# Expert FFN kernel: ordering of the input-transpose counter between ScalarE, VectorE and TensorE, and the staging views for x

A Trainium2 kernel in Tile, reviewed for correctness before it was run.

## The reference

~~~python
import numpy as np
def setup_inputs():
    n_experts, capacity, hidden, expert_hidden = 8, 256, 512, 2048
    return {
        "x": np.random.randn(n_experts, capacity, hidden).astype(np.float32),
        "w1": np.random.randn(n_experts, hidden, expert_hidden).astype(np.float32),
        "w2": np.random.randn(n_experts, expert_hidden, hidden).astype(np.float32),
        "b1": np.random.randn(n_experts, expert_hidden).astype(np.float32),
        "b2": np.random.randn(n_experts, hidden).astype(np.float32),
    }
def reference(x: np.ndarray, w1: np.ndarray, w2: np.ndarray,
              b1: np.ndarray, b2: np.ndarray) -> np.ndarray:
    h = np.matmul(x, w1) + b1[:, np.newaxis, :]
    h = np.maximum(h, 0)
    return (np.matmul(h, w2) + b2[:, np.newaxis, :]).astype(np.float32)
import numpy as _np_drawn
_drawn = setup_inputs
def setup_inputs():
    _np_drawn.random.seed(5911908)
    return _drawn()
~~~

## The kernel before

This version failed with a semaphore race:

~~~text
SemaphoreRace: DVE (I-459) increments semaphore 123:xT_full from 2 to 3 and is not ordered after PE (I-513)'s wait for it >= 2, which can be met by Activation (I-155) (incremented it to 1), Activation (I-157) (incremented it to 2) and also by Activation (I-155) (incremented it to 1) and this update: on hardware the wait may pass after either.
~~~

~~~python
from contextlib import ExitStack
import concourse.bass as bass
import concourse.tile as tile
from concourse import bass_utils, mybir
from concourse._compat import with_exitstack
@with_exitstack
def kernel_body(
    ctx: ExitStack,
    tc: tile.TileContext,
    x: bass.AP,
    w1: bass.AP,
    w2: bass.AP,
    b1: bass.AP,
    b2: bass.AP,
    out: bass.AP,
):
    nc = tc.nc
    fp32 = mybir.dt.float32
    fp16 = mybir.dt.float16
    relu_of = mybir.ActivationFunctionType.Relu
    E, T, H = x.shape
    M = w1.shape[2]
    P = 128
    nTB = T // P
    nKC = H // P
    nJ = M // P
    B = 32
    nB = P // B
    LAG = 3
    NW = 3
    NX = 4
    NH = LAG + 1
    NPH = 4
    GROUPS = {0: 4, 4: 2}
    GROUP_OF = {f + i: (f, n) for f, n in GROUPS.items() for i in range(n)}
    FIRST = {0: 1, 1: 1, 2: 2, 4: 4}
    X_OF = {f + i: (f, n, i) for f, n in FIRST.items() for i in range(n)}
    CUT = {E - 2: nJ // 2, E - 1: 11 * nJ // 16}
    nQ = 2
    QJ = nJ // nQ
    ENDS = nTB * nQ
    def sb(name, shape, dt=fp16):
        return nc.alloc_sbuf_tensor(name, shape, dt).ap()
    w1_f = sb("w1sb", [P, NW * nKC * M + nJ])
    w1_sb = w1_f[:, 0 : NW * nKC * M].rearrange("p (n kc m) -> p n kc m", n=NW, kc=nKC)
    w2_sb = sb("w2sb", [P, NW, nJ, H])
    hT = sb("hTsb", [P, NH, nJ, T])
    xT = sb("xTsb", [P, NX, nKC, T])
    x16 = {f: sb(f"x16_{f}", [P, n * nTB, H]) for f, n in FIRST.items()}
    grouped = {f: sb(f"outg{f}", [P, n * nTB, H], fp32) for f, n in GROUPS.items()}
    pair = [sb(f"pair{i}", [P, nTB, H], fp32) for i in range(2)]
    b2_sb = sb("b2sb", [1, E * H])
    b1_rows = sb("b1rows", [E * nB, M // nB], fp32)
    b1T = sb("b1T", [P, nJ * B + nB - 1], fp32)
    ident = sb("ident", [P, P])
    ones1 = sb("ones1", [1, P])
    steps = hT[:, NH - 1, 0 : B * B // T, :].rearrange("p a (n c) -> p (a n) c", c=B)
    steps_turned = hT[:, NH - 1, B * B // T : 2 * B * B // T, :].rearrange(
        "p a (n c) -> p (a n) c", c=B)
    ph = [nc.alloc_psum_tensor(f"ph{i}", [P, 512], fp32).ap() for i in range(NPH)]
    po = nc.alloc_psum_tensor("po", [P, 2, nTB, 512], fp32).ap()
    def sem(name):
        return nc.alloc_semaphore(name)
    s_x = sem("s_x")
    s_w1 = [sem(f"s_w1_{i}") for i in range(NW)]
    s_w2 = {(e, h): sem(f"s_w2_{e}_{h}") for e in range(E) for h in range(2 if e in CUT else 1)}
    s_out = {e: sem(f"s_out{e}") for e in (0, 4, E - 2)}
    memsets = sem("memsets")
    turned_steps = sem("turned_steps")
    made_ident = sem("made_ident")
    halves = sem("halves")
    pt_full = sem("pt_full")
    b1T_full = sem("b1T_full")
    xT_full = sem("xT_full")
    w1_in = sem("w1_in")
    w2_in = sem("w2_in")
    ph_full = sem("ph_full")
    ph_free = sem("ph_free")
    po_full = sem("po_full")
    po_free_a = sem("po_free_a")
    po_free_d = sem("po_free_d")
    def rows_of(e):
        return P // GROUP_OF[e][1] if e in GROUP_OF else P
    def x_rows(e):
        return FIRST[X_OF[e][0]] * nTB
    def relu(e, j):
        rows = rows_of(e)
        R = x_rows(e)
        to, columns = hT[:, e % NH, j, :], ph[j % NPH][:, 0:T]
        if T // rows > R:
            m = T // rows // R
            to = to.rearrange("p (m r i) -> p m r i", m=m, r=R)
            columns = columns.rearrange("p (r i m) -> p m r i", r=R, m=m)
        else:
            m = R // (T // rows)
            to = to.rearrange("p (r i m) -> p r i m", m=m, i=rows // m)
            columns = columns.rearrange("p (m r i) -> p r i m", m=m, i=rows // m)
        at = j * B + e * nB + nB - 1
        return nc.scalar.activation(
            out=to, in_=columns, func=relu_of, bias=b1T[:, at : at + 1], scale=1.0)
    def result(e):
        if e in GROUP_OF:
            first, n = GROUP_OF[e]
            return grouped[first], (e - first) * (P // n), P // n, n
        return pair[e - (E - 2)], 0, P, 1
    def evict(e, lo, hi, k, copy):
        t, at, rows, split = result(e)
        return copy(
            out=t.rearrange("p (tb s) h -> p tb s h", s=split)[at : at + rows, lo:hi, k, :],
            in_=po[k * rows : (k + 1) * rows, e % 2, lo:hi, 0:H])
    def scalar_from(e):
        return 0 if e in GROUP_OF else nTB // 2
    def out_of(first, n):
        return out[first : first + n].rearrange("e (p r) h -> (e p) r h", r=n * nTB)
    x32 = {e: pair[e] for e in range(2)}
    x32[2] = grouped[0][:, 0 : FIRST[2] * nTB, :]
    def w1_of(e):
        return w1[e].rearrange("(p kc) m -> p kc m", kc=nKC)
    def x_of(first):
        n = FIRST[first]
        return x[first : first + n].rearrange("e (p r) h -> (e p) r h", r=n * nTB)
    def run_sync():
        s = nc.sync
        for step in range(E + LAG):
            if step < E:
                s.wait_ge(s_w1[step % NW], 16 * (step // NW + 1 + (step % NW == 1)))
                s.sem_inc(w1_in, 1)
            if step >= LAG:
                e = step - LAG
                for h in range(2):
                    if (e, h) in s_w2:
                        s.wait_ge(s_w2[e, h], 16)
                    s.sem_inc(w2_in, nQ // 2)
                    if e == E - 1 and h == 0:
                        s.wait_ge(po_free_a, E)
                        s.wait_ge(po_free_d, E)
                        s.dma_start(out=out_of(E - 2, 1), in_=pair[0]).then_inc(s_out[E - 2], 16)
    def run_gpsimd():
        g = nc.gpsimd
        def load_w1(e):
            if e >= NW:
                g.wait_ge(ph_full, nJ * (e - NW + 1))
            g.dma_start(out=w1_sb[:, e % NW], in_=w1_of(e)).then_inc(s_w1[e % NW], 16)
        def load_w2(e):
            if e >= NW:
                g.wait_ge(po_full, ENDS * (e - NW + 1))
            src = w2[e].rearrange("(p j) h -> p j h", j=nJ)
            cuts = (0, CUT[e], nJ) if e in CUT else (0, nJ)
            for h, (lo, hi) in enumerate(zip(cuts, cuts[1:])):
                g.dma_start(
                    out=w2_sb[:, e % NW, lo:hi], in_=src[:, lo:hi]).then_inc(s_w2[e, h], 16)
        load_w1(0)
        g.dma_start(
            out=b2_sb, in_=b2.rearrange("e h -> (e h)").rearrange("(o f) -> o f", o=1),
        ).then_inc(s_w1[1], 16)
        g.memset(steps, 0.0).then_inc(memsets, 1)
        g.memset(ident, 0.0).then_inc(memsets, 1)
        g.memset(ones1, 1.0).then_inc(memsets, 1)
        g.wait_ge(memsets, 1)
        g.memset(steps.rearrange("p n c -> p (n c)")[:, :: B + 1], 1.0).then_inc(memsets, 1)
        for step in range(1, E + LAG):
            if step < E:
                if step in FIRST and step > 1:
                    g.dma_start(out=x16[step], in_=x_of(step)).then_inc(s_x, 16)
                load_w1(step)
            if step == NW - 1:
                tc.wait_critical_data_deps()
            if step >= LAG:
                load_w2(step - LAG)
        g.wait_ge(s_w2[E - 1, 0], 16)
        for first in sorted(GROUPS, reverse=True):
            done = 1 + first + GROUPS[first]
            g.wait_ge(po_free_a, done)
            g.dma_start(out=out_of(first, GROUPS[first]), in_=grouped[first]).then_inc(
                s_out[first], 16)
    def run_scalar():
        a = nc.scalar
        for e in range(2):
            a.copy(out=x16[e], in_=x32[e]).then_inc(halves, 1)
        a.wait_ge(turned_steps, 1)
        marks = {0: (ph_free, NPH), 1: (po_free_a, 1), nB - 1: (made_ident, 1)}
        for b in range(nB):
            part = slice(b * B, (b + 1) * B)
            ins = a.copy(out=ident[part, part], in_=steps_turned[part, :, 0])
            if b in marks:
                ins.then_inc(*marks[b])
        for e in range(2):
            a.wait_ge(pt_full, e + 1)
            a.copy(
                out=xT[:, e],
                in_=ph[2 + e].bitcast(fp16).rearrange("p (kc t) -> p kc t", kc=nKC),
            ).then_inc(xT_full, 1)
        a.wait_ge(b1T_full, 1)
        for step in range(E + LAG):
            if step < E:
                for j in range(nJ):
                    a.wait_ge(ph_full, nJ * step + j + 1)
                    relu(step, j).then_inc(ph_free, 1)
            if step >= LAG:
                e = step - LAG
                a.wait_ge(po_full, ENDS * (e + 1))
                for k in range(result(e)[3]):
                    ins = evict(e, scalar_from(e), nTB, k, a.copy)
                ins.then_inc(po_free_a, 1)
    def run_vector():
        v = nc.vector
        v.wait_ge(memsets, 4)
        v.transpose(out=steps_turned, in_=steps).then_inc(turned_steps, 1)
        for b in range(nB):
            ins = v.transpose(
                out=b1T[b * B : (b + 1) * B, nB - 1 - b : nB - 1 - b + nJ * B],
                in_=b1_rows.rearrange("r (i j) -> r j i", j=nJ))
            if b == 0:
                ins.then_inc(po_free_d, 1 + len(GROUP_OF))
        ins.then_inc(b1T_full, 1)
        def turn(e):
            first, n, at = X_OF[e]
            R, wide = n * nTB, P // n
            if at == 0:
                v.wait_ge(s_x, 16 if first == 2 else 32)
            if e >= NX:
                v.wait_ge(ph_full, nJ * (e - NX + 1))
            to = xT[:, e % NX].rearrange("p kc (r i) -> p kc r i", r=R)
            for half in range(wide // B):
                p0 = at * wide + half * B
                for b in range(nB):
                    src = x16[first][p0 : p0 + B, :, b * (H // nB) : (b + 1) * (H // nB)]
                    ins = v.transpose(
                        out=to[b * B : (b + 1) * B, :, :, half * B : (half + 1) * B],
                        in_=src.rearrange("p r (i kc) -> p kc r i", kc=nKC))
            ins.then_inc(xT_full, 1)
        turn(2)
        turn(3)
        for e in range(E):
            if e + NX < E:
                turn(e + NX)
            if scalar_from(e):
                v.wait_ge(po_full, ENDS * (e + 1) - 1)
                for k in range(result(e)[3]):
                    ins = evict(e, 0, scalar_from(e), k, v.tensor_copy)
                ins.then_inc(po_free_d, 1)
    def run_tensor():
        t = nc.tensor
        t.wait_ge(made_ident, 1)
        for e in range(2):
            t.wait_ge(halves, e + 1)
            pt = ph[2 + e].bitcast(fp16).rearrange("p (kc r i) -> p kc r i", kc=nKC, r=nTB)
            for r in range(nTB):
                rows = x16[e][:, r, :].rearrange("p (i kc) -> p kc i", kc=nKC)
                for kc in range(nKC):
                    ins = t.transpose(out=pt[:, kc, r, :], in_=rows[:, kc, :], identity=ident)
            ins.then_inc(pt_full, 1)
        t.wait_ge(xT_full, 2)
        mult, mod, least = (getattr(mybir.AluOpType, n) for n in ("mult", "python_mod", "min"))
        xT_f = xT.rearrange("p n kc t -> p (n kc t)")
        w2_f = w2_sb.rearrange("p n j h -> p (n j h)")
        hT_f = hT.rearrange("p n j t -> p (n j t)")
        po_f = po.rearrange("p n tb h -> p (n tb h)")
        names = ("due", "w1_at", "x_at", "due2", "w2_at", "h_at", "o_at", "b_at", "next_e", "all_h", "next_s")
        due, w1_at, x_at, due2, w2_at, h_at, o_at, b_at, next_e, all_h, next_s = (
            t.alloc_register(n) for n in names)
        t.reg_mov(x_at, 0)
        for r in (w1_at, due2, w2_at, h_at, o_at, b_at, next_e):
            t.reg_add(r, x_at, 0)
        t.reg_add(due, x_at, 2)
        t.reg_add(next_s, x_at, 1)
        def val(r, top, low=0):
            return t.snap(r, min_val=low, max_val=top)
        def turn_over(r, by, size):
            t.reg_add(r, r, by)
            t.reg_alu(r, r, size, mod)
        def ahead(*aps, weights=False):
            t.keepalive_nop([t.lower_ap(ap, for_matmul_weights=weights) for ap in aps])
        def w1_cols(at, i, kc):
            return w1_f[:, bass.ds(at + (kc * M + i), M)].rearrange(
                "p (q j) -> p q j", j=nJ)[:, :, 0]
        with t.Fori(0, E + LAG) as s:
            with t.If(s < E):
                turn = val(next_s, E, 1)
                t.wait_ge(w1_in, turn)
                t.wait_ge(xT_full, turn)
                t.reg_add(next_s, next_s, 1)
                x_e = val(x_at, (NX - 1) * nKC * T)
                x_cols = [xT_f[:, bass.ds(x_e + kc * T, T)] for kc in range(nKC)]
                ahead(*x_cols[0:2])
                ahead(*x_cols[2:4])
                with t.Fori(0, nJ // NPH):
                    w1_j = val(w1_at, (NW - 1) * nKC * M + nJ - NPH)
                    for i in range(NPH):
                        if i % 2 == 0:
                            t.wait_ge(ph_free, val(due, E * nJ, 1))
                        for kc in range(nKC):
                            if kc % 2 == 0:
                                ahead(w1_cols(w1_j, i, kc), w1_cols(w1_j, i, kc + 1), weights=True)
                            if i % 2 == 1 and kc == nKC - 1:
                                t.reg_add(due, due, 2)
                            ins = t.matmul(
                                out=ph[i][:, 0:T],
                                lhsT=w1_cols(w1_j, i, kc),
                                rhs=x_cols[kc],
                                start=(kc == 0),
                                stop=(kc == nKC - 1),
                            )
                        ins.then_inc(ph_full, 1)
                    t.reg_add(w1_at, w1_at, NPH)
                turn_over(w1_at, nKC * M - nJ, NW * nKC * M)
                turn_over(x_at, nKC * T, NX * nKC * T)
            with t.If(s >= LAG):
                o = val(o_at, nTB * 512)
                b_e = val(b_at, (E - 1) * H)
                for tb in range(nTB):
                    t.matmul(
                        out=po_f[:, bass.ds(o + tb * 512, H)],
                        lhsT=ones1,
                        rhs=b2_sb[0:1, bass.ds(b_e, H)],
                        start=True,
                        stop=False,
                        skip_group_check=True,
                    )
                with t.Fori(0, nQ):
                    t.reg_add(due2, due2, 1)
                    t.wait_ge(w2_in, val(due2, nQ * E, 1))
                    w_e = val(w2_at, (NW * nJ - QJ) * H)
                    h_e = val(h_at, (NH * nJ - QJ) * T)
                    for tb in range(nTB):
                        for j in range(QJ):
                            ins = t.matmul(
                                out=po_f[:, bass.ds(o + tb * 512, H)],
                                lhsT=hT_f[:, bass.ds(h_e + (j * T + tb * P), P)],
                                rhs=w2_f[:, bass.ds(w_e + j * H, H)],
                                start=False,
                                stop=(j == QJ - 1),
                                skip_group_check=True,
                            )
                        ins.then_inc(po_full, 1)
                    turn_over(w2_at, QJ * H, NW * nJ * H)
                    turn_over(h_at, QJ * T, NH * nJ * T)
                turn_over(o_at, nTB * 512, 2 * nTB * 512)
                t.reg_add(b_at, b_at, H)
                t.reg_add(next_e, next_e, 1)
                t.reg_alu(all_h, next_e, nJ, mult)
                t.reg_add(all_h, all_h, nJ + NPH)
                t.reg_alu(all_h, all_h, E * nJ + NPH, least)
                done, turned = val(next_e, E, 1), val(all_h, E * nJ + NPH, 1)
                t.wait_ge(po_free_a, done)
                t.wait_ge(po_free_d, done)
                t.wait_ge(ph_free, turned)
    def first_loads():
        for to, rows in (
            (x32[0], x_of(0)),
            (x32[1], x_of(1)),
            (b1_rows, b1.rearrange("e (b i) -> (e b) i", b=nB)),
        ):
            tc.keep_in_program_order(nc.sync.dma_start(out=to, in_=rows))
    first_loads()
    with tc.tile_critical(sync_engine=mybir.EngineType.Pool, no_gpsimd_drain=True):
        run_gpsimd()
        run_sync()
        run_scalar()
        run_vector()
        run_tensor()
        nc.sync.wait_ge(po_free_a, 1 + E)
        nc.sync.wait_ge(po_free_d, 1 + E)
    last = tc.keep_in_program_order(nc.sync.dma_start(out=out_of(E - 1, 1), in_=pair[1]))
    with tc.issue_after(last.ins):
        landed = nc.sync.alloc_register("landed")
        nc.sync.reg_mov(landed, 16)
        whole = nc.sync.snap(landed, min_val=1, max_val=16)
        for done in s_out.values():
            nc.sync.wait_ge(done, whole)
        nc.sync.sem_inc(w1_in, 1)
_INS = ['x', 'w1', 'w2', 'b1', 'b2']
_OUTS = [((8, 256, 512), 'float32')]
def kernel(**inputs):
    import numpy as _np
    import concourse.bacc as _bacc
    import concourse.tile as _tile
    from concourse import mybir as _mybir
    from concourse.bass_utils import run_bass_kernel_spmd as _run
    nc = _bacc.Bacc("TRN2", target_bir_lowering=False, num_devices=1)
    arrays, args = {}, []
    for name in _INS:
        a = _np.ascontiguousarray(inputs[name])
        if a.dtype.kind in "iu":
            a = a.astype(_np.int64)
        arrays[f"in_{name}_dram"] = a
        args.append(nc.dram_tensor(f"in_{name}_dram", a.shape, _mybir.dt.from_np(a.dtype), kind="ExternalInput").ap())
    for i, (shape, dtype) in enumerate(_OUTS):
        dt = _mybir.dt.from_np(_np.dtype(dtype))
        args.append(nc.dram_tensor(f"out_{i}_dram", shape, dt, kind="ExternalOutput").ap())
    with _tile.TileContext(nc) as tc:
        kernel_body(tc, *args)
    r = _run(nc, [arrays], core_ids=[0])
    got = tuple(r.results[0][f"out_{i}_dram"] for i in range(len(_OUTS)))
    return got[0]
~~~

## The change

The kernel computes relu(x·w1 + b1)·w2 + b2 for eight experts, with hand-placed semaphores inside one critical section. Experts 0 and 1 are transposed on TensorE and copied out by ScalarE. The later experts arrive as fp16 casting loads and are transposed on VectorE, and all of them count on `xT_full`. The change makes VectorE wait until both ScalarE increments are in before it adds its own, so each value of `xT_full` names one fixed set of finished experts. It also drops a staging view for expert 2 that is no longer read.

~~~diff
--- before.py
+++ after.py
@@ -112,9 +112,8 @@
         return 0 if e in GROUP_OF else nTB // 2
     def out_of(first, n):
         return out[first : first + n].rearrange("e (p r) h -> (e p) r h", r=n * nTB)
     x32 = {e: pair[e] for e in range(2)}
-    x32[2] = grouped[0][:, 0 : FIRST[2] * nTB, :]
     def w1_of(e):
         return w1[e].rearrange("(p kc) m -> p kc m", kc=nKC)
     def x_of(first):
         n = FIRST[first]
@@ -228,8 +227,9 @@
                     ins = v.transpose(
                         out=to[b * B : (b + 1) * B, :, :, half * B : (half + 1) * B],
                         in_=src.rearrange("p r (i kc) -> p kc r i", kc=nKC))
             ins.then_inc(xT_full, 1)
+        v.wait_ge(xT_full, 2)
         turn(2)
         turn(3)
         for e in range(E):
             if e + NX < E:
~~~

## The check

The check is the build for the chip, then a run in the instruction-level simulator with its race detector on. The run must end, and the outputs must be finite and agree with the reference within bounds. The ways it can end:

A. it passes
B. a data race: two accesses to the same memory (SBUF, PSUM or DRAM) that nothing orders, a PSUM bank conflict among them
C. a semaphore race: a wait that different increments can meet, or an increment or clear that is not ordered with a wait and can change what the wait sees
D. deadlock or hang: instructions wait on each other for ever, whether the build finds the cycle, the simulator stops, or the run times out
E. NaN or inf turns up in an output or on the way
F. wrong values: finite, but they differ from the reference by more than the check allows
G. a read of memory that was never written or still holds another tile's data, or an access out of bounds
H. the build refuses the kernel: no space, an operand or instruction that the hardware rules do not allow, or a check of the builder such as low-precision accumulation
I. the chip stops the program with an error

## The review, before the run

**The reported race on `xT_full`.** ScalarE raises it to 1 and 2, and VectorE raises it to 3..8. With `v.wait_ge(xT_full, 2)` ahead of `turn(2)`, VectorE's first increment has both ScalarE increments in its past. TensorE's `t.wait_ge(xT_full, 2)` can then be met only by those two. Later waits for 3..8 are met by VectorE increments in program order. Closed.

**Deadlock from the new wait.** ScalarE's two increments need `halves`, `turned_steps`, `made_ident` and `pt_full`. VectorE gives `turned_steps` and `b1T_full` before the new wait, and nothing earlier needs `turn(2)`. Safe.

**Removed view.** `x32[2]` has no reader; the copies and `first_loads` use only keys 0 and 1. Safe.

**`ph` banks.** `ph_free` starts at 4 and `due` runs 2, 4, …, 128. The wait at j+2 covers relu j-4 and j-3. The transposes in `ph[2]` and `ph[3]` are drained before the loop by the wait for 2. Safe.

**`hT`.** Relu of step s+1 rewrites the slot read by the second product of step s, and TensorE issues that product before the next `ph_full`. `all_h` = 16·next_e + 20 covers the next expert's relus. Safe.

**`po`.** Four `po_full` per expert. `po_free_a` starts at 1 and `po_free_d` at 7, both ending at 9. The waits 1..8 protect the two alternating halves. Safe.

**Weights.** `load_w1(e)` waits for `ph_full` 16(e-2), and `load_w2(e)` for `po_full` 4(e-2). `s_w1[1]` also counts b2, and its first wait is 32, so both DMAs are needed. The third increment follows `ph_full` ≥ 32, hence `w1_in` ≥ 2, hence SP's wait. `s_w2` has one semaphore per piece. Safe.

**Layouts.** The tokens 2p+r, 4p+r and 8p+r map through both relu branches to the output rows of groups of 32, 64 and 128. b1 and w1 both use m = 16p+j. SBUF is roughly 196 KiB per partition and PSUM is exactly eight banks. Safe.

**`s_x`, the doubtful place.** Two Pool DMAs count on it: `g.dma_start(out=x16[step], in_=x_of(step)).then_inc(s_x, 16)` at steps 2 and 4. VectorE waits `v.wait_ge(s_x, 16 if first == 2 else 32)`. The wait for 16 is sound only if the second DMA is issued after that wait has passed, or after the first DMA is known complete.

Before the second DMA, Pool waits for `memsets`, the critical data dependencies, and `ph_full` ≥ 16 inside `load_w1(3)`. Those 16 increments are TensorE's step 0. Step 0 needs `made_ident`, `halves`, `xT_full` ≥ 2, `w1_in` ≥ 1 and `ph_free` up to 16. The relus behind `ph_free` need `b1T_full`, which VectorE gives before `turn(2)`.

None of these passes through VectorE's wait on `s_x` or the completion of the expert-2 load. The next `ph_full` wait, for 32, comes in `load_w1(4)`, after the second x DMA. Even that one needs only experts 0 and 1.

So the increment from 16 to 32 is unordered with the wait for 16. That wait can be met by the first load or by the second. Sharing the Pool queue is no cure. The Trainium skill ("DMA: Bandwidth & Descriptors") says completions of DMAs in flight are not ordered by their queue, and that two sharing a semaphore can fill an early count together. The kernel itself avoids this elsewhere: the two cut pieces of `s_w2` have separate semaphores.

In the usual timing the expert-2 load lands long before the second x load, so values should be right. The earlier report came at `turn(2)`'s increment, probably before the second `s_x` increment, so that report does not clear `s_x`. What stays open is whether the detector treats two loads from one Pool queue as ordered. A separate semaphore for the second load would settle it.

Least trust: the shared `s_x`.

A 0.30, B 0.03, C 0.60, D 0.02, E 0.005, F 0.02, G 0.01, H 0.01, I 0.005

Forecast: C

## The result

The version failed with a semaphore race.

~~~text
SemaphoreRace: Pool (I-74) increments semaphore 100:s_x from 16 to 32 and is not ordered after DVE (I-453)'s wait for it >= 16, which can be met by Pool (I-68) (incremented it to 16) and also by this update: on hardware the wait may pass after either.
~~~

## The repair

A later version passed the same check. Against the failing version:

~~~diff
--- before.py
+++ after.py
@@ -61,7 +61,7 @@
     po = nc.alloc_psum_tensor("po", [P, 2, nTB, 512], fp32).ap()
     def sem(name):
         return nc.alloc_semaphore(name)
-    s_x = sem("s_x")
+    s_x = {first: sem(f"s_x{first}") for first in FIRST if first > 1}
     s_w1 = [sem(f"s_w1_{i}") for i in range(NW)]
     s_w2 = {(e, h): sem(f"s_w2_{e}_{h}") for e in range(E) for h in range(2 if e in CUT else 1)}
     s_out = {e: sem(f"s_out{e}") for e in (0, 4, E - 2)}
@@ -159,8 +159,8 @@
         g.memset(steps.rearrange("p n c -> p (n c)")[:, :: B + 1], 1.0).then_inc(memsets, 1)
         for step in range(1, E + LAG):
             if step < E:
-                if step in FIRST and step > 1:
-                    g.dma_start(out=x16[step], in_=x_of(step)).then_inc(s_x, 16)
+                if step in s_x:
+                    g.dma_start(out=x16[step], in_=x_of(step)).then_inc(s_x[step], 16)
                 load_w1(step)
             if step == NW - 1:
                 tc.wait_critical_data_deps()
@@ -216,7 +216,7 @@
             first, n, at = X_OF[e]
             R, wide = n * nTB, P // n
             if at == 0:
-                v.wait_ge(s_x, 16 if first == 2 else 32)
+                v.wait_ge(s_x[first], 16)
             if e >= NX:
                 v.wait_ge(ph_full, nJ * (e - NX + 1))
             to = xT[:, e % NX].rearrange("p kc (r i) -> p kc r i", r=R)
~~~

## Why

**The fault.** Two DMAs count on one semaphore. Pool issues `g.dma_start(out=x16[step], in_=x_of(step)).then_inc(s_x, 16)` for each step that passes `if step in FIRST and step > 1`. With `FIRST = {0: 1, 1: 1, 2: 2, 4: 4}` those are steps 2 and 4. The first load brings experts 2 and 3, the second experts 4 to 7.

VectorE waits with `v.wait_ge(s_x, 16 if first == 2 else 32)`. The wait for 16 belongs to `turn(2)`; `turn(3)` has `at == 1` and does not wait; `turn(4)` waits for 32. So the message's I-453 is the wait in `turn(2)`. As `s_x` has only two increments, I-68 is the step-2 load and I-74 the step-4 load.

**Why nothing orders them.** For the wait for 16 to have one meaning, the second increment must come after that wait has passed, or after the first load is known to have landed. Between the two loads Pool meets `tc.wait_critical_data_deps()` and, inside `load_w1(3)`, `g.wait_ge(ph_full, nJ * (e - NW + 1))`, which is 16.

Those 16 increments are TensorE's step 0. They need `xT_full` at 2 (ScalarE's two copies), `w1_in` at 1, and `ph_free`. The relus behind `ph_free` need `b1T_full`, which VectorE gives before `turn(2)`. None of this passes through VectorE's wait on `s_x` or through completion of the step-2 load. The next `ph_full` wait, in `load_w1(4)`, stands after the second x load.

So the second load's 16 can be counted while VectorE has not yet passed its wait. That is the tool's "can be met by Pool (I-68) (incremented it to 16) and also by this update". The wait for 32 is sound, because it needs both loads.

**What the change did.** The `s_x` lines are the same in the version before, which reported `xT_full`. The line `v.wait_ge(xT_full, 2)` puts both ScalarE increments in the past of VectorE's first one. The passing version keeps it, so that race is gone. The removed `x32[2]` had no reader and played no part. Whether the version before would also have reported `s_x` with only the first race cured in another way is not run.

**The repair.** `s_x = {first: sem(f"s_x{first}") for first in FIRST if first > 1}` makes one semaphore per load. `.then_inc(s_x[step], 16)` and `v.wait_ge(s_x[first], 16)` use them. Each semaphore now has one increment of 16 and one wait for 16, so the wait can be met only by the load whose data is about to be read. All these lines belong together, and `if step in s_x` selects the same steps 2 and 4 as before.

This is a cure, not a silencing: the wait now proves what the code needs, that `x16[2]` or `x16[4]` has landed. No extra wait is added and no order of work changes. No part of the repair is unrelated.

**Not settled.** The runs show no output values for the failing version, so they do not show whether any read of `x16[2]` would have been early. They also do not show how far apart the two loads lie in time.

## On a chip

It can do harm in principle: the Trainium skill ("DMA: Bandwidth & Descriptors") reports that two DMAs in flight on one semaphore can let an early wait pass before the first has fully landed, with stale reads seen on trn2 in one test program. Here that would make VectorE transpose parts of `x16[2]` that had not arrived. No chip run is shown, and because Pool issues two w1 loads and the first w2 load and waits for TensorE's first step between the two x loads, it may be rare.

## The review in hindsight

The review was right, in letter and in place. The step that decided it was to list what Pool waits for between its two x loads and follow each wait back: `ph_full` at 16 leads to TensorE's step 0, and "None of these passes through VectorE's wait on `s_x` or the completion of the expert-2 load." It also noted that the next `ph_full` wait comes only after the second load.

Just as useful, it did not take the earlier report as a clean bill for the untouched lines: "that report does not clear `s_x`". It checked many semaphores outside the diff as well as `xT_full`.

It left one point open, "whether the detector treats two loads from one Pool queue as ordered", and this held back its certainty. The run answers it: the detector did not accept the shared queue as an order here. The review's remark that a separate semaphore for the second load would settle it is the repair that passed.

## What to carry to other kernels

When a race report is cured, check every other shared semaphore with the same question, because the report names one race and the lines it does not name may hold another. For each wait below the final value of a semaphore that DMAs raise, find the code that keeps the next increment from being issued until that wait has passed, or until the increments that the wait counts are known to be in; issue from one queue is not such an order for DMAs. Where no such code exists, give each DMA in flight its own semaphore.
